# A change to a kernel

A Trainium2 kernel in raw Bass. Each change is traced through the code before it is run; then its result is given, and at the end why.

## The inputs

From the reference program:

~~~python
D_MODEL = 1024
BATCH = 1
SEQ = 256
DEPTH = 2
GRID_W = 64
CTX_LEN = 256
N_MIXERS = 2
EXPAND = 2
D_INNER = EXPAND * D_MODEL
HG_HEAD_DIM = 128
HG_HEADS = D_INNER // HG_HEAD_DIM
HG_CHUNK = 32
N_HG_LAYERS = (DEPTH + 1) // 2
MLA_NOPE_DIM = 128
MLA_ROPE_DIM = 64
MLA_V_DIM = 128
MLA_HEADS = D_INNER // MLA_V_DIM
MLA_Q_RANK = D_MODEL // 4
MLA_KV_RANK = D_MODEL // 8
MLA_SCALE = (MLA_NOPE_DIM + MLA_ROPE_DIM) ** -0.5
N_MLA_LAYERS = DEPTH // 2
ROPE_THETA = 10000.0
ROPE_AXIS_DIM = MLA_ROPE_DIM // 2
Q_BLOCK = 128
NORM_EPS = 1e-6
N_Q_HEADS = 8
N_KV_HEADS = 2
HEAD_DIM = 64
Q_PER_KV = N_Q_HEADS // N_KV_HEADS
ATTN_WIDTH = N_Q_HEADS * HEAD_DIM
KV_WIDTH = N_KV_HEADS * HEAD_DIM
WINDOW = 128
BLOCK = 128
ROPE_BASE = 10000.0
POOL_GROUPS = 4
POOL_GROUP_DIM = 64
POOL_WIDTH = POOL_GROUPS * POOL_GROUP_DIM
POOL_WINDOWS = (2, 4, 8, 16)
FOURIER_GROUPS = 4
FOURIER_GROUP_DIM = 64
FOURIER_WIDTH = FOURIER_GROUPS * FOURIER_GROUP_DIM
N_BRANCHES = 3
D_FF = 2816
def setup_inputs(seed=0):
    out = dict(first_inputs(seed))
    for name, value in second_inputs(seed + 1).items():
        if name != "x":
            out[name + "_2"] = value
    return out
def setup_inputs(seed=0):
    import zlib
    import numpy as np
    out = dict(_drawn_inputs(seed))
    spreads = {}
    factors = {'mla_qa_norm': 2.774,
     'ctx_2': 4.292,
     'norm_mix_2': 8.0,
     'norm_ffn_2': 8.0,
     'attn_sink_2': 8.0,
     'pool_scale_2': 8.0}
    for name, (base, spread) in spreads.items():
        noise = np.random.default_rng([zlib.crc32(name.encode()), seed]).standard_normal(out[name].shape)
        drawn = base * np.exp(spread * noise) if base else spread * noise
        out[name] = __import__('jax').numpy.asarray(drawn.astype(out[name].dtype))
    for name, factor in factors.items():
        out[name] = (out[name] * factor).astype(out[name].dtype)
    return out
~~~

## The kernel

This version passes the check below. Parts that the changes do not touch are left out, as marked.

~~~python
import concourse.bass as bass
from concourse import mybir
from contextlib import ExitStack, contextmanager
import numpy as np
D = 1024
KT = D // 128
CTX = 256
LAT = 256
T = CTX + LAT
NG = T // 128
EPS = 1e-6
HG_HEADS = 16
# ... lines 13 to 24 left out
def wait_apart(eng, sem, value):
    if not isinstance(value, int):
        reg = eng.to_reg(value)
        eng.wait_ge(sem, 1)
        eng.wait_ge(sem, reg)
        return
    eng.wait_ge(sem, value)
def raised(n):
    return n + 1
class Steps:
    def __init__(self, eng, sem):
        self.eng, self.sem, self.n = eng, sem, 0
    def mark(self, ins):
        self.n = self.n + 1
        ins.then_inc(self.sem, 1)
    def settle(self):
        self.eng.wait_ge(self.sem, self.n)
# ... lines 42 to 45 left out
    def loop(self, first, end, per):
        base = self.n
        with self.eng.Fori(first, end) as i:
            self.n = base + (i - first) * per
            yield i
            if self.max_of(self.n) != base + (end - 1 - first) * per + per:
                raise ValueError(f"a turn links {self.max_of(self.n) - base - (end - 1 - first) * per} steps")
        self.n = base + (end - first) * per
# ... lines 54 to 56 left out
class Ring:
    WORDS = 12288
    def __init__(self, mem, loaded, used):
        self.mem, self.loaded, self.used = mem, loaded, used
        self.stages, self.count, self.loads = {}, 0, [0] * len(loaded)
        self.last = []
    def stage(self, name, slots, words, turns, parts):
        need = []
        for j in range(slots):
            lo, hi = j * words, (j + 1) * words
            need.append(max([n + 1 for a, b, s, n in self.last if (a < hi and lo < b) or s == j], default=0))
        self.stages[name] = dict(slots=slots, words=words, turns=turns, parts=parts, first=self.count,
                                 loads=list(self.loads), need=need)
        for j in range(slots):
            self.last.append((j * words, (j + 1) * words, j, self.count + slots * (turns - 1) + j))
            self.loads[j] += 16 * parts[j] * turns
        self.count += slots * turns
        if slots * words > self.WORDS:
            raise ValueError("the slots do not fit")
    def slot(self, name, j):
        w = self.stages[name]["words"]
        return self.mem[:, j * w:(j + 1) * w]
    def wait_loaded(self, eng, name, j, turn):
        s = self.stages[name]
        eng.wait_ge(self.loaded[j], s["loads"][j] + 16 * s["parts"][j] * (turn + 1))
    def fill(self, sp, name, copies):
        s = self.stages[name]
        def turn_of(t, first):
            for j in range(s["slots"]):
                need = s["need"][j] if first else s["first"] + s["slots"] * (t - 1) + j + 1
                if not first or need:
                    wait_apart(sp, self.used, need)
                for dst, src in copies(j, t):
                    sp.dma_start(dst, src).then_inc(self.loaded[j], 16)
        turn_of(0, True)
        if s["turns"] > 1:
            with sp.Fori(1, s["turns"]) as t:
                turn_of(t, False)
def build(nc, w, const, out):
    F32, I32 = mybir.dt.float32, mybir.dt.int32
    ALU, ACT, AX = mybir.AluOpType, mybir.ActivationFunctionType, mybir.AxisListType.X
    V, S, PE = nc.vector, nc.scalar, nc.tensor
    ctx = ExitStack()
    with ctx:
        def sb(name, words, dt=F32):
            return ctx.enter_context(nc.sbuf_tensor(name, [128, words], dt))[:, :]
        def sem(name):
            return ctx.enter_context(nc.semaphore(name))
        ps = ctx.enter_context(nc.psum_tensor("ps", [128, 8, 512], F32))[:, :, :]
        STAT = 7
        def view(ap, *dims, at=0):
            return bass.AP(ap.tensor, ap.offset + at, [list(ap.ap[0])] + [list(d) for d in dims])
        xT = sb("xT", KT * T).rearrange("p (k t) -> p k t", k=KT)
        hT = sb("hT", KT * T).rearrange("p (k t) -> p k t", k=KT)
        ring_mem = sb("ring_mem", Ring.WORDS)
        ident = sb("ident", 128)
        ones = sb("ones1024", 128)
        VEC = 520
        vecs = sb("vecs", VEC)
        COND, PRE, POST, MIX, FFN, FINAL, OG, QAG, KVG, PSC, ADAB, MODB, CONV = (
            0, 32, 48, 64, 80, 96, 104, 105, 107, 108, 112, 160, 256)
        sil = sb("sil", 32)
# ... lines 119 to 125 left out
        ARENA = 29100
        arena = sb("arena", ARENA)
        class Place:
            def __init__(self, at=0):
                self.at = at
            def __call__(self, words):
                a, self.at = self.at, self.at + words
                if self.at > ARENA:
                    raise ValueError(f"the arena is {self.at - ARENA} words short")
                return arena[:, a:a + words]
# ... lines 136 to 141 stand in the diff
        k_st = at(2 * PC).rearrange("p (d c) -> p d c", d=2)
        q_st = at(PC)
        v_st = at(NG * 256).rearrange("p (g c) -> p g c", g=NG)
        sg = at(2 * T).rearrange("p (b t) -> p b t", b=2)
        Qw, Kw, Tw = at(2 * PC), at(2 * PC), at(2 * PC)
        k_sum = at(PC)
        A_w = at(PC).rearrange("p (u t) -> p u t", u=UNITS)
# ... lines 149 to 203 left out
        acc = at(4 * T).rearrange("p (b t) -> p b t", b=4)
        sgf = at(2 * T).rearrange("p (b t) -> p b t", b=2)
        o_out = arena[:, 0:2 * D].rearrange("p (g d) -> p g d", g=2)
        loaded = [sem(f"slot{j}_loaded") for j in range(6)]
        strips_used = sem("strips_used")
        x_loaded, ctx2_loaded, vec_loaded, tab_loaded, msk_loaded = sem("x_loaded"), sem("ctx2_loaded"), sem("vec_loaded"), sem("tab_loaded"), sem("msk_loaded")
        dve_step, act_step, pool_step = sem("dve_step"), sem("act_step"), sem("pool_step")
# ... lines 211 to 216 stand in the diff
            sem("squared"), sem("stat_summed"), sem("root_ready"), sem("normed"), sem("h_ready"))
        proj_full, act_freed, dve_freed, sig_ready = sem("proj_full"), sem("act_freed"), sem("dve_freed"), sem("sig_ready")
        kc_ready = sem("kc_ready")
        unpacked, moved, lv_full, lv_free, merged = (
            sem("unpacked"), sem("moved"), sem("lv_full"), sem("lv_free"), sem("merged"))
        kt_full, kt_free, st_full, st_ready, o_full, o_squared, ms_full, rt_ready, o_ready = (
            sem("kt_full"), sem("kt_free"), sem("st_full"), sem("st_ready"), sem("o_full"), sem("o_squared"),
            sem("ms_full"), sem("rt_ready"), sem("o_ready"))
        y_kept, x_added = sem("y_kept"), sem("x_added")
        mp_full, mp_act_kept, mp_dve_kept, rot_full, z_signed, z_kept = (
            sem("mp_full"), sem("mp_act_kept"), sem("mp_dve_kept"), sem("rot_full"), sem("z_signed"), sem("z_kept"))
        s_full, s_max, s_exp, p_ready, pt_full, pt_kept, pv_full, pv_kept = (
            sem("s_full"), sem("s_max"), sem("s_exp"), sem("p_ready"), sem("pt_full"), sem("pt_kept"), sem("pv_full"),
            sem("pv_kept"))
        in_full, in_act_kept, in_dve_kept, qj_ready, k_turned = (
            sem("in_full"), sem("in_act_kept"), sem("in_dve_kept"), sem("qj_ready"), sem("k_turned"))
        br_full, br_act_kept, br_dve_kept = sem("br_full"), sem("br_act_kept"), sem("br_dve_kept")
        mg_full, gates_ready, mg_read, y_ready, out_full = (
            sem("mg_full"), sem("gates_ready"), sem("mg_read"), sem("y_ready"), sem("out_full"))
# ... lines 236 to 242 stand in the diff
        ring.stage("mla_z", 4, 2048, 2, [1] * 4)
        ring.stage("mla_b", 2, 1280, PAIRS // 2, [5, 5])
        ring.stage("mla_out", 4, 2048, 2, [1] * 4)
        for l in range(2):
            ring.stage(f"in{l}", 5, 2048, 1, [1, 4, 4, 1, 1])
            ring.stage(f"merge{l}", 4, 2048, 4, [1, 1, 1, 4])
            ring.stage(f"out{l}", 4, 2048, 1, [1] * 4)
            ring.stage(f"up{l}", 2, 2048, FT // 2, [2] * 2)
            ring.stage(f"down{l}", 4, FT * 128, 2, [1] * 4)
        NORMS = [("hg_pre", 8), ("hg_post", 8), ("mla_pre", 8), ("qa", 2), ("kva", 1), ("mla_post", 8),
                 ("mix0", 8), ("ffn0", 8), ("mix1", 8), ("ffn1", 8), ("final", 8)]
        norm_no = {name: n for n, (name, _) in enumerate(NORMS)}
        sq_base = {name: sum(k for _, k in NORMS[:n]) for n, (name, _) in enumerate(NORMS)}
        HNORMS = [("hg_pre", 2), ("mla_pre", 2), ("mix0", 2), ("ffn0", 2), ("mix1", 2), ("ffn1", 1)]
        h_no = {name: n for n, (name, _) in enumerate(HNORMS)}
        h_base = {name: 8 * sum(p for _, p in HNORMS[:n]) for n, (name, _) in enumerate(HNORMS)}
        h_end = {name: h_base[name] + 8 * p for name, p in HNORMS}
        def norm_scalar(act, name, src, sq, n, between=lambda: None):
            k_n = dict(NORMS)[name]
            for k in range(k_n):
                S.activation(sq(k), src(k), ACT.Square).then_inc(squared, 1)
            between()
            act.wait_ge(stat_summed, norm_no[name] + 1)
            if norm_no[name]:
                act.wait_ge(normed, sq_base[name])
            S.activation(root[:, 0:n], ps[:, STAT, 0:n], ACT.Sqrt, bias=eps, scale=8.0 / k_n).then_inc(root_ready, 1)
        def norm_tensor(pe, name, sq, ones_, n):
            k_n = dict(NORMS)[name]
            if norm_no[name]:
                pe.wait_ge(root_ready, norm_no[name])
            for k in range(k_n):
                pe.wait_ge(squared, sq_base[name] + k + 1)
                mm = PE.matmul(ps[:, STAT, 0:n], ones_, sq(k), start=k == 0, stop=k == k_n - 1)
            mm.then_inc(stat_summed, 1)
# ... lines 277 to 281 left out
        def normed_vector(name, src, c0, c1):
            for k in range(8):
                V.tensor_tensor(hT[:, k, c0:c1], src(k), rstd[:, 0:c1 - c0], ALU.mult).then_inc(normed, 1)
        MOD_COLS = 1024
        def mod_tiles(i, s):
            if isinstance(i, int) and i == 0:
                return ("ada_w", 0, 2) if s == 0 else ("ada_w", 1, 0)
            if isinstance(i, int) and i == PAIRS - 1:
                return ("ada_w", 1, 1 + s)
# ... lines 291 to 295 left out
        def mod_keep_scalar(act, number, bank, full, count):
            act.wait_ge(full, count)
            if not (isinstance(number, int) and number == 0):
                act.wait_ge(mod_turned, number)
            S.activation(mod_rows, bank[:, 0:256], ACT.Copy).then_inc(rows_kept, 1)
        def mod_turn_tensor(pe, number, bank):
            pe.wait_ge(rows_kept, number + 1)
            for c in range(2):
                mm = PE.transpose(bank[:, 256 + c * 128:256 + c * 128 + 128], mod_rows[:, c * 128:c * 128 + 128], ident)
            mm.then_inc(mod_turned, 1)
        def mod_add_vector(dve, number, bank, dst, group, bias):
            dve.wait_ge(mod_turned, number + 1)
            V.tensor_tensor(view(dst, (4, 4), (2, 2), (1, 2), at=group * 16), view(bank, (32, 4), (128, 2), (1, 2), at=256),
                            view(vecs, (2, 4), (1, 2), (0, 2), at=group * 8 + bias), ALU.add).then_inc(mod_ready, 1)
        def mod_half_tensor(pe, bank, cond, half, wm):
            for k in range(half * 4, half * 4 + 4):
                for c in range(4):
                    mm = PE.matmul(bank[c * 32:c * 32 + 32, 0:256], sil_cols[:, cond * 16 + 2 * k:cond * 16 + 2 * k + 32],
                                   wm[:, k % 4, c * 256:c * 256 + 256], start=k == 0, stop=k == 7)
            return mm
        def mod_target(name, l):
            return (mod_a if name == "ada_w" else mod_b)[l], (ADAB + 24 * l if name == "ada_w" else MODB + 48 * l)
        def modulate_scalar(act, name, shift, halves):
            act.wait_ge(coef_ready, h_no[name] + 1)
            for k in range(8):
                act.wait_ge(normed, sq_base[name] + k + 1)
                for c in halves:
                    cols = slice(c * 256, c * 256 + 256)
                    S.activation(hT[:, k, cols], hT[:, k, cols], ACT.Identity, scale=coef[:, k, c:c + 1],
# ... lines 325 to 327 left out
        rows = lambda ap: ap.rearrange("(k p) -> k p", p=128)
        rows2 = lambda ap: ap.rearrange("l (k p) -> (l k) p", p=128)
        VROWS = (112, 48, 96, 88, 88, 88)
        conv = w["conv_w_2"].rearrange("l c (k p) -> (l c k) p", p=128)
        VSRC = [((0, 0, 8), rows(w["c_ctx"])), ((0, 8, 16), rows2(w["c"])), ((0, 16, 24), rows(w["c_ctx_2"])),
                ((0, 24, 32), rows2(w["c_2"])), ((0, 32, 48), rows2(w["norm_pre"])), ((0, 48, 64), rows2(w["norm_post"])),
                ((0, 64, 80), rows2(w["norm_mix_2"])), ((0, 80, 96), rows2(w["norm_ffn_2"])), ((0, 96, 104), rows(w["norm_final_2"])),
                ((0, 104, 105), w["hg_o_norm"]), ((0, 105, 107), rows2(w["mla_qa_norm"])), ((0, 107, 108), w["mla_kva_norm"]),
                ((0, 108, 112), rows2(w["pool_scale_2"])), ((1, 0, 48), rows2(w["ada_b"])), ((2, 0, 96), rows2(w["b_mod_2"]))]
        VSRC += [((3 + n, 0, 88), conv[88 * n:88 * n + 88, :]) for n in range(3)]
# ... lines 338 to 343 stand in the diff
        masks_i = masks.bitcast(I32).rearrange("p (l t) -> p l t", l=LEVELS)
        block = ctx.enter_context(nc.Block())
        wk = {n: w[n].rearrange("l (k p) n -> l p k n", p=128) for n in
              ("ada_w", "hg_w_in", "hg_w_out", "mla_w_in", "mla_w_qb", "mla_w_kvb", "mla_w_out", "w_mod_2", "w_in_2",
               "w_br_pool_2", "w_br_four_2", "w_out_2", "w_up_2", "w_down_2")}
        def strip(name, j, k):
            return ring.slot(name, j).rearrange("p (k n) -> p k n", k=k)
        HG_ORDER = (2, 3, 0, 4, 1)
        @block.sync
        def _(sp):
            sp.dma_start(x_in[:, 0:2, :], w["ctx"][0].rearrange("(g p) d -> p g d", p=128)).then_inc(x_loaded, 16)
            sp.dma_start(x_in[:, 2:4, :], w["x"][0].rearrange("(g p) d -> p g d", p=128)).then_inc(x_loaded, 16)
# ... lines 356 to 362 stand in the diff
                             ).then_inc(loaded[j], 16)
            def mod_load(i, h):
# ... lines 365 to 374 stand in the diff
                    if h < 3:
                        mod_load(i, h + 1)
                    else:
                        strip_load(i, 4)
                    if not last:
                        wait_apart(sp, strips_used, i * 5 + (hg_first + h + 1))
                        strip_load(i + 1, h)
            hg_turn_loads(0)
            sp.wait_ge(strips_used, hg_first + 5)
            mod_load(1, 0)
            with sp.Fori(1, PAIRS - 2) as i:
                hg_turn_loads(i)
                wait_apart(sp, strips_used, i * 5 + (hg_first + 5))
                mod_load(i + 1, 0)
            hg_turn_loads(PAIRS - 2)
            sp.wait_ge(strips_used, (PAIRS - 2) * 5 + (hg_first + 5))
            mod_load(PAIRS - 1, 0)
            hg_turn_loads(PAIRS - 1, True)
            ring.fill(sp, "hg_out", lambda j, t: [(strip("hg_out", j, 16), wk["hg_w_out"][0][:, :, bass.ds(t * 512 + j * 128, 128)])])
            mw = wk["mla_w_in"][0]
            ring.fill(sp, "mla_a", lambda j, t: [(strip("mla_a", 0, 8), mw[:, :, 0:256])] if j == 0 else
                      [(strip("mla_a", 1, 8)[:, :, 0:192], mw[:, :, 256:448]),
                       (strip("mla_a", 1, 8)[:, :, 192:256], mw[:, :, 384:448])])
            ring.fill(sp, "mla_z", lambda j, t: [(strip("mla_z", j, 8), mw[:, :, bass.ds(t * 1024 + j * 256 + 448, 256)])])
            def mla_b(j, t):
# ... lines 400 to 403 left out
                for k in range(2):
                    src = wk["mla_w_qb"][0][:, k, bass.ds(pair * (2 * QB_W), 2 * QB_W)].rearrange("p (h c) -> p h c", h=2)
                    out_ += [(nope[:, k], src[:, :, 0:128]), (rope[:, k], src[:, :, 128:192])]
                return out_ + [(ring.slot("mla_b", j)[:, 768:1280], wk["mla_w_kvb"][0][:, 0, bass.ds(pair * (2 * KVB_W), 2 * KVB_W)])]
            ring.fill(sp, "mla_b", mla_b)
            ring.fill(sp, "mla_out", lambda j, t: [(strip("mla_out", j, 16), wk["mla_w_out"][0][:, :, bass.ds(t * 512 + j * 128, 128)])])
            for l in range(2):
                def w_in(j, t):
                    s = strip(f"in{l}", j, 8)
                    if j not in (1, 2):
                        return [(s, wk["w_in_2"][l][:, :, j * 256:j * 256 + 256])]
                    s = s.rearrange("p k (n h c) -> p k n h c", n=2, h=2)
                    return [(s[:, :, n, h, :], wk["w_in_2"][l][:, :, 256 + h * 256 + j * 128 - 128 + n * 64:][:, :, 0:64])
                            for n in range(2) for h in range(2)]
                ring.fill(sp, f"in{l}", w_in)
                def merge(j, t):
                    if j < 3:
                        return [(strip(f"merge{l}", j, 8), wk["w_in_2"][l][:, :, bass.ds(t * 256 + (1280 + j * 1024), 256)])]
                    s = strip(f"merge{l}", 3, 8)
                    cols = bass.ds(t * 256, 256)
                    a = w["w_br_attn_2"][l].rearrange("(h j p) n -> h p j n", h=2, p=64)
                    return [(s[0:64, 0:4, :], a[0][:, :, cols]), (s[64:128, 0:4, :], a[1][:, :, cols]),
                            (s[:, 4:6, :], wk["w_br_pool_2"][l][:, :, cols]), (s[:, 6:8, :], wk["w_br_four_2"][l][:, :, cols])]
                ring.fill(sp, f"merge{l}", merge)
                ring.fill(sp, f"out{l}", lambda j, t: [(strip(f"out{l}", j, 8), wk["w_out_2"][l][:, :, j * 256:j * 256 + 256])])
                ring.fill(sp, f"up{l}", lambda j, t: [
                    (strip(f"up{l}", j, 8)[:, :, 0:128], wk["w_up_2"][l][:, :, bass.ds((t * 2 + j) * 128, 128)]),
                    (strip(f"up{l}", j, 8)[:, :, 128:256], wk["w_up_2"][l][:, :, bass.ds((t * 2 + j) * 128 + D_FF, 128)])])
                ring.fill(sp, f"down{l}", lambda j, t: [(strip(f"down{l}", j, FT), wk["w_down_2"][l][:, :, bass.ds(t * 512 + j * 128, 128)])])
            for g in range(4):
                sp.wait_ge(out_kept, g + 1)
            sp.dma_start(out[0].rearrange("(g p) d -> p g d", p=128), o_out).then_inc(out_stored, 16)
            sp.wait_ge(out_stored, 16)
        def wait_h(pe, name, k):
            pe.wait_ge(h_ready, h_base[name] + dict(HNORMS)[name] * (k + 1))
        def strip_used(mm):
            mm.then_inc(strips_used, 1)
        def comb(buf, h, u=None):
            n = (PC if u is None else 128) // (2 * h)
# ... lines 443 to 455 stand in the diff
                name, l, group = mod_tiles(i, h // 2)
                if h == 0 and not (isinstance(i, int) and i == 0):
                    pe.wait_ge(mod_ready, i * 2 + 2)
                if h == 2 and not (isinstance(i, int) and i == 0):
                    pe.wait_ge(o_ready, raised(i * 2 - 2))
                pe.wait_ge(mod_loaded, i * 64 + (h * 16 + 16))
                mm = mod_half_tensor(pe, mod_bank(h // 2), 0 if name == "ada_w" else 1, h % 2, mod_mem)
# ... lines 463 to 466 left out
        def hg_project_tensor(pe, i, idx):
# ... lines 468 to 481 left out
            bank = ps[:, idx % 2, :]
            wj = strip("hg_in", j, 8)
            if j < 4:
                for k in range(8):
                    if first_turn and idx == 0:
                        wait_h(pe, "hg_pre", k)
                    mm = PE.matmul(bank, wj[:, k, m * 128:m * 128 + 128], hT[:, k, :], start=k == 0, stop=k == 7)
                if m == 1:
                    strip_used(mm)
                    return
                mm.then_inc(proj_full, 1)
            else:
                for g in range(2):
                    tok = (2 * m + g) * 128
                    for k in range(8):
                        mm = PE.matmul(bank[:, g * 256:g * 256 + 256], hT[:, k, tok:tok + 128], wj[:, k, :],
                                       start=k == 0, stop=k == 7)
                if m == 1:
                    strip_used(mm)
                    return
                mm.then_inc(proj_full, 1)
        def wait_projected(eng, i, idx):
            if idx % 2:
                eng.wait_ge(strips_used, ring.stages["hg_in"]["first"] + i * 5 + (idx + 1) // 2)
# ... lines 506 to 566 left out
        def hg_mean_tensor(pe, i):
            for hd in range(2):
                pe.wait_ge(o_squared, i * 2 + hd + 1)
                PE.matmul(ps[:, MSB[hd], :], ones, o_sq[:, hd, :], start=True, stop=True).then_inc(ms_full, 1)
# ... lines 571 to 582 left out
        def outer_tensor(pe, name, src, n, kts, freed, freed_base, ready, done=()):
            def turn(t, reused):
                for j in range(4):
# ... lines 586 to 589 left out
                    wj = strip(name, j, kts)
# ... lines 591 to 599 left out
        def wait_strip(eng, name, j, t):
            s = ring.stages[name]
            eng.wait_ge(strips_used, t * s["slots"] + (s["first"] + j + 1))
        def mla_in_tensor(pe):
            ring.wait_loaded(pe, "mla_a", 0, 0)
            wj = strip("mla_a", 0, 8)
# ... lines 606 to 613 left out
            wj = strip("mla_a", 1, 8)
# ... lines 615 to 618 left out
            with pe.Fori(0, 2) as t:
                for j in range(4):
                    ring.wait_loaded(pe, "mla_z", j, t)
                    pe.wait_ge(z_kept, raised(t * 4 + max(j - 1, 0)))
                    wj = strip("mla_z", j, 8)
# ... lines 624 to 634 left out
        def mla_project_tensor(pe, p, j, t):
# ... lines 636 to 639 left out
            first = isinstance(p, int) and p == 0
# ... lines 641 to 708 left out
        def in_tensor(pe, l):
# ... lines 710 to 714 left out
            wj = strip(name, 0, 8)
# ... lines 716 to 725 left out
            for j in range(4):
                if j == 2:
                    ring.wait_loaded(pe, name, 2, 0)
                wj = strip(name, 1 + j // 2, 8)
# ... lines 730 to 736 left out
            for s, first_bank in ((3, 6), (4, 0)):
# ... lines 738 to 741 left out
                wj = strip(name, s, 8)
# ... lines 743 to 792 left out
        def branches_tensor(pe, l):
# ... lines 794 to 805 left out
            for ct in range(2):
                for s in seqs:
                    bank = 2 + n
# ... lines 809 to 826 left out
        def merge_tensor(pe, l):
# ... lines 828 to 831 left out
            with pe.Fori(0, 4) as t:
                for m in range(2):
                    for j in range(3):
# ... lines 835 to 838 left out
                        wj = strip(name, j, 8)
                        for k in range(8):
                            mm = PE.matmul(ps[:, j, 0:n], wj[:, k, m * 128:m * 128 + 128], hT[:, k, c0:T], start=k == 0, stop=k == 7)
                        if m == 0:
                            mm.then_inc(mg_full, 1)
                        else:
                            strip_used(mm)
# ... lines 846 to 848 left out
                    wj = strip(name, 3, 8)
                    for j, (k0, k1) in enumerate(((0, 4), (4, 6), (6, 8))):
                        for k in range(k0, k1):
                            mm = PE.matmul(ps[:, 3 + j, 0:n], wj[:, k, m * 128:m * 128 + 128], brT[:, k, c0:T],
# ... lines 853 to 855 left out
                strip_used(mm)
        def wait_merge(eng, l, t, m, bank):
            if m == 1 and bank in (0, 1, 2, 5):
                wait_strip(eng, f"merge{l}", min(bank, 3), t)
            else:
                eng.wait_ge(mg_full, t * 8 + (32 * l + (4 if m else 1) + bank))
        def out_tensor(pe, l):
            n, c0 = T - CTX * l, CTX * l
            pe.wait_ge(gates_ready, raised(24 * l + 24))
            for j in range(4):
                ring.wait_loaded(pe, f"out{l}", j, 0)
                wj = strip(f"out{l}", j, 8)
                for m in range(2):
                    for k in range(8):
                        if j == 0 and m == 0:
                            pe.wait_ge(y_ready, raised(8 * l + k + 1))
                        mm = PE.matmul(ps[:, 2 * j + m, 0:n], wj[:, k, m * 128:m * 128 + 128], yT[:, k, c0:T],
# ... lines 873 to 875 left out
                strip_used(mm)
        def up_tensor(pe, l):
            n, c0 = T - CTX * l, CTX * l
            name = f"up{l}"
            def turn(t, reused):
                for j in range(2):
# ... lines 882 to 884 left out
                    wj = strip(name, j, 8)
                    for m in range(2):
                        for k in range(8):
                            if not reused and j == 0 and m == 0:
                                wait_h(pe, f"ffn{l}", k)
                            mm = PE.matmul(ps[:, 2 * j + m, 0:n], wj[:, k, m * 128:m * 128 + 128], hT[:, k, c0:T],
                                           start=k == 0, stop=k == 7)
                    strip_used(mm)
            turn(0, False)
            with pe.Fori(1, FT // 2) as t:
                turn(t, True)
        XB = dict(hg_out=0, mla_out=8, out0=16, down0=24, out1=32, down1=40)
# ... lines 897 to 909 stand in the diff
                    pe.wait_ge(x_copied, k - 3)
# ... lines 911 to 921 stand in the diff
            for idx in range(10):
                hg_project_tensor(pe, 0, idx)
                hg_mods_tensor(pe, 0, idx)
            def hg_turn_all(i):
                for idx in range(10):
                    hg_project_tensor(pe, i, idx)
                    if idx in (7, 9):
# ... lines 929 to 937 left out
            for idx in range(10):
                hg_core_after(pe, PAIRS - 1, idx)
                for j, k in early[4 * idx:4 * idx + 4]:
# ... lines 941 to 944 left out
                    PE.matmul(ps[:, j, :], strip("hg_out", j, 16)[:, k, :], oz[:, k, :], start=k == 0, stop=False)
# ... lines 946 to 949 left out
            norm_tensor(pe, "hg_post", lambda k: oz[:, k, :], ones, T)
            norm_tensor(pe, "mla_pre", lambda k: hT[:, k, :], ones, T)
# ... lines 952 to 955 left out
            for k in range(KT):
                for g in range(2):
                    mm = PE.transpose(ps[:, 4 + k // 2, (k % 2) * 256 + g * 128:(k % 2) * 256 + g * 128 + 128],
                                      ctx2_in[:, g, k * 128:k * 128 + 128], ident)
# ... lines 960 to 962 left out
            pe.wait_ge(x_copied, KT + 4)
            norm_tensor(pe, "mla_post", lambda k: ozm[:, k, :], ones, LAT)
            for l in range(2):
                n, c0 = T - CTX * l, CTX * l
                norm_tensor(pe, f"mix{l}", lambda k: hT[:, k, :], ones, T)
# ... lines 968 to 972 left out
                norm_tensor(pe, f"ffn{l}", lambda k: hT[:, k, 0:n], ones, n)
# ... lines 974 to 977 left out
            norm_tensor(pe, "final", lambda k: hT[:, k, 0:LAT], ones, LAT)
            pe.wait_ge(h_ready, FINAL_READY)
            for k in range(KT):
                for g in range(2):
                    mm = PE.transpose(ps[:, k // 2, (k % 2) * 256 + g * 128:(k % 2) * 256 + g * 128 + 128],
                                      hT[:, k, g * 128:g * 128 + 128], ident)
                if k % 2:
                    mm.then_inc(o_turned, 1)
        def hg_project_scalar(act, i, idx):
            wait_projected(act, i, idx)
            bank = ps[:, idx % 2, :]
            m = idx % 2
            first_turn = isinstance(i, int) and i == 0
            if idx < 4:
# ... lines 992 to 995 left out
                S.activation(f_st[:, d, m * T:m * T + T], bank, ACT.Sigmoid)
                S.activation(k_st[:, d, m * T:m * T + T], bank, ACT.Sigmoid, scale=-1.0).then_inc(act_freed, 1)
            elif idx < 8:
# ... lines 999 to 1002 left out
                S.activation(sg[:, m, :], bank, ACT.Sigmoid).then_inc(sig_ready, 1)
            else:
                S.activation(v_st[:, 2 * m:2 * m + 2, :], bank, ACT.Copy).then_inc(act_freed, 1)
        def hg_keys_scalar(act, i, term):
# ... lines 1007 to 1011 left out
            S.activation(view(K_c, (2 * h, PC // (2 * h)), (h, 2), (1, h)), comb(Kw, h), ACT.Copy).then_inc(kc_ready, 1)
# ... lines 1013 to 1016 left out
        def hg_turn_scalar(act, i):
            for n in range(4):
                act.wait_ge(kt_full, i * 4 + n + 1)
                d, half = divmod(n, 2)
                S.activation(kTw[:, d, half * 4:half * 4 + 4, :], ps[:, KTB[n % 2], :], ACT.Copy).then_inc(kt_free, 1)
        def hg_mean_scalar(act, i):
            for hd in range(2):
                act.wait_ge(o_full, raised(i * 2 + hd + 1))
                S.activation(o_sq[:, hd, :], ps[:, OB[hd], :], ACT.Square).then_inc(o_squared, 1)
            for hd in range(2):
                act.wait_ge(ms_full, i * 2 + hd + 1)
                S.activation(hg_root[hd], ps[:, MSB[hd], :], ACT.Sqrt, bias=eps, scale=8.0).then_inc(rt_ready, 1)
        hg_root = (root, rstd)
        def y_scalar(act, name, n, base_):
            with act.Fori(0, 2) as t:
                for j in range(4):
                    wait_strip(act, name, j, t)
                    S.activation(view(hT, (1, n), at=t * (4 * T) + j * T), ps[:, j, 0:n], ACT.Copy).then_inc(y_kept, 1)
        def mla_scalar(act):
            with act.Fori(0, 2) as t:
                for j in range(4):
                    wait_strip(act, "mla_z", j, t)
                    act.wait_ge(z_kept, raised(t * 4 + max(j - 1, 0)))
                    S.activation(sgm[:, j % 2, :], ps[:, 3 + j % 2, :], ACT.Sigmoid).then_inc(z_signed, 1)
# ... lines 1041 to 1043 left out
            def query_keep(p):
                act.wait_ge(mp_full, p * 5 + 1)
                S.activation(qn.rearrange("p h t -> p (h t)"), ps[:, 4, :], ACT.Copy).then_inc(mp_act_kept, 1)
            def keys_keep(p):
                for hd in range(2):
                    act.wait_ge(mp_full, p * 5 + 3 + hd)
                    S.activation(kn[:, hd, :], ps[:, 6 + hd, :], ACT.Copy).then_inc(mp_act_kept, 1)
# ... lines 1051 to 1071 left out
        def in_scalar(act, l):
# ... lines 1073 to 1075 left out
            S.activation(kb, ps[:, 0, :], ACT.Copy).then_inc(in_act_kept, 1)
            for j in range(4):
# ... lines 1078 to 1081 left out
                S.activation(q_raw[:, j, 0:T - c0], ps[:, 2 + j, 0:T - c0], ACT.Copy).then_inc(in_act_kept, 1)
        def attend_scalar(act, l):
# ... lines 1084 to 1087 left out
            with act.Fori(0, 4) as j:
                def exp(c):
# ... lines 1090 to 1092 left out
                    S.activation(sc[:, c % 4, 0:nk], sc[:, c % 4, 0:nk], ACT.Exp, bias=stb[:, c % 4, 1:2],
                                 accum_out=stb[:, c % 4, 2:3])
                    S.activation(stb[:, c % 4, 3:4], sink[:, bass.ds(j + (l * 8 + h2 * 4), 1)], ACT.Exp,
                                 bias=stb[:, c % 4, 1:2]).then_inc(s_exp, 1)
                def keep(c):
# ... lines 1098 to 1102 left out
                    S.activation(PTb[:, 0:kgs, (g % 2) * 128:(g % 2) * 128 + 128],
# ... lines 1104 to 1113 left out
                S.activation(view(brT, (1, T - CTX * l), at=j * T + CTX * l), ps[:, 7, CTX * l:T], ACT.Copy).then_inc(pv_kept, 1)
        def branches_scalar(act, l):
            b = base(l)
            ns = 2 - l
            for gp in range(2):
                act.wait_ge(br_full, b["br"] + 2 + 2 * ns + gp + 1)
                S.activation(brT[:, 4 + gp, l * 256:T], ps[:, gp, l * 256:T], ACT.Identity,
                             scale=vecs[:, PSC + 2 * l + gp:PSC + 2 * l + gp + 1]).then_inc(br_act_kept, 1)
            for ct in range(2):
                act.wait_ge(br_full, b["br"] + 4 + 2 * ns + ns * (ct + 1))
                S.activation(brT[:, 6 + ct, l * 256:T], ps[:, 6 + ct, l * 256:T], ACT.Copy).then_inc(br_act_kept, 1)
        def merge_scalar(act, l):
            n = T - CTX * l
            with act.Fori(0, 4) as t:
                for m in range(2):
                    act.wait_ge(mg_read, raised(t * 2 + (m + 8 * l)))
                    for j in range(3):
                        wait_merge(act, l, t, m, j)
                        S.activation(gts[:, j, 0:n], ps[:, j, 0:n], ACT.Sigmoid).then_inc(gates_ready, 1)
        def up_scalar(act, l):
            n = T - CTX * l
            def tap(k, f, part):
                return vecs[:, bass.ds(f + (CONV + (l * 3 + k) * 44 + part * FT), 1)]
            with act.Fori(0, FT // 2) as t:
                for j in range(2):
# ... lines 1139 to 1142 left out
                    for part in range(2):
                        S.activation(acc[:, 2 * j + part, 0:n], ps[:, 2 * j + part, 0:n], ACT.Identity,
                                     scale=tap(1, f, part)).then_inc(tap_ready, 1)
                for j in range(2):
                    f = t * 2 + j
                    act.wait_ge(conv_ready, f + (FT * l + 1))
                    S.activation(sgf[:, j, 0:n], acc[:, 2 * j + 1, 0:n], ACT.Sigmoid).then_inc(sf_ready, 1)
        @block.scalar
        def _(act):
            for rows, src in VSRC[0::2]:
                tile_, r0, r1 = rows
                act.dma_start(v_in[tile_][r0:r1, :], src).then_inc(vec_loaded, 16)
# ... lines 1155 to 1166 stand in the diff
                hg_mods_scalar(act, 0, idx)
                hg_project_scalar(act, 0, idx)
            def hg_turn_all(i):
                for idx in range(10):
                    if idx < LEVELS:
                        hg_keys_scalar(act, i - 1, idx + 1)
# ... lines 1173 to 1186 left out
            norm_scalar(act, "hg_post", lambda k: hT[:, k, :], lambda k: oz[:, k, :], T)
            act.wait_ge(x_added, 8)
            norm_scalar(act, "mla_pre", xcol, lambda k: hT[:, k, :], T)
# ... lines 1190 to 1193 left out
            norm_scalar(act, "mla_post", lambda k: hT[:, k, 0:LAT], lambda k: ozm[:, k, :], LAT)
            for l in range(2):
                n, c0 = T - CTX * l, CTX * l
                act.wait_ge(x_added, 16 + 16 * l)
                act.wait_ge(x_copied, KT + 4)
                norm_scalar(act, f"mix{l}", xcol, lambda k: hT[:, k, :], T)
# ... lines 1200 to 1205 left out
                norm_scalar(act, f"ffn{l}", lambda k: xT[:, k, c0:T], lambda k: hT[:, k, 0:n], n)
# ... lines 1207 to 1209 left out
            norm_scalar(act, "final", lambda k: xT[:, k, CTX:T], lambda k: hT[:, k, 0:LAT], LAT)
            for k in range(8):
                act.wait_ge(normed, sq_base["final"] + k + 1)
                S.activation(hT[:, k, 0:LAT], hT[:, k, 0:LAT], ACT.Identity, scale=vecs[:, FINAL + k:FINAL + k + 1]).then_inc(h_ready, 1)
        def hg_unpack_vector(dve, st, i):
            first = isinstance(i, int) and i == 0
            if not first:
# ... lines 1217 to 1222 left out
            if not first:
# ... lines 1224 to 1263 left out
        def hg_gate_vector(dve, i, idx):
# ... lines 1265 to 1267 left out
            bank = ps[:, idx % 2, :]
            if idx < 6:
                if idx == 4 and not first_turn:
                    dve.wait_ge(lv_full, i * 16 - 14)
                V.tensor_tensor(q_st[:, m * T:m * T + T], bank, sg[:, m, :], ALU.mult).then_inc(dve_freed, 1)
            else:
                V.tensor_tensor(view(oz, (1, T), at=(i * 2 + m) * T), bank, sg[:, m, :], ALU.mult).then_inc(dve_freed, 1)
# ... lines 1275 to 1277 left out
        def hg_read_vector(dve, st, i):
            for hd in range(2):
                zs = view(oz, (1, T), at=(i * 2 + hd) * T)
                st.link(V.tensor_tensor(o_tmp[:, hd, :], ps[:, OB[hd], :], zs, ALU.mult))
                V.scalar_tensor_tensor(zs, o_tmp[:, hd, :], vecs[:, OG:OG + 1], hg_root[hd], ALU.mult, ALU.mult).then_inc(o_ready, 1)
        def post_vector(dve, st, name, gate, gain, c0, n):
            st.link(V.tensor_tensor(coef, gate, view(gain, (1, 8), (0, 2)), ALU.mult))
            norm_vector(dve, st, name, n)
            for k in range(8):
                V.tensor_tensor(hT[:, k, 0:n], hT[:, k, 0:n], rstd[:, 0:n], ALU.mult).then_inc(normed, 1)
# ... lines 1288 to 1303 left out
        def mla_vector(dve, st):
# ... lines 1305 to 1319 left out
            V.scalar_tensor_tensor(kva, kva, vecs[:, KVG:KVG + 1], rstd, ALU.mult, ALU.mult).then_inc(normed, 1)
# ... lines 1321 to 1359 left out
        def in_vector(dve, st, l):
# ... lines 1361 to 1363 left out
            for s, buf, bank in ((3, ub, 6), (4, fb, 0)):
                for n in range(2 - l):
# ... lines 1366 to 1370 left out
                    V.tensor_copy(buf[:, g:g + 2, :], ps[:, bank + n, :]).then_inc(in_dve_kept, 1)
# ... lines 1372 to 1441 left out
        def add_gated(k, bank, gate, l):
            for c in range(l, 2):
                cols = view(xT, (1, 256), at=k * T + c * 256)
                ins = V.scalar_tensor_tensor(cols, ps[:, bank, (c - l) * 256:(c - l) * 256 + 256],
# ... lines 1446 to 1456 left out
        def up_vector(dve, st, l):
            n, ns = T - CTX * l, 2 - l
            def tap(k, f, part):
                return vecs[:, bass.ds(f + (CONV + (l * 3 + k) * 44 + part * FT), 1)]
# ... lines 1461 to 1483 left out
                    add_gated(t * 4 + j, j, lambda k, c: view(mod_b[l], (1, 1), at=(k + 40) * 2 + c), l)
        @block.vector
        def _(dve):
            st = Steps(dve, dve_step)
            V.memset(ones, 1.0 / 1024)
            V.memset(eps, EPS)
            for n, raised_sem in enumerate((rt_ready, o_ready, z_kept, pt_kept, pv_kept, gates_ready, mg_read, y_ready, hid_ready, o_full)):
# ... lines 1491 to 1510 stand in the diff
            normed_vector("hg_pre", xcol, 0, T)
            mod_add_vector(dve, 0, ps[:, 4, :], mod_a[0], 0, ADAB)
            mod_add_vector(dve, 1, ps[:, 5, :], mod_a[0], 1, ADAB)
            dve.wait_ge(mod_ready, 2)
            modulate_coef(st, mod_a[0][:, 8:16, :], vecs[:, PRE:PRE + 8])
            for idx in range(4, 8):
                if idx == 5:
# ... lines 1518 to 1521 left out
            def core(i, gates, first=False):
                hg_scores_vector(dve, st, i, 0)
                for term in range(1, 8):
                    hg_scores_vector(dve, st, i, term)
                    if gates and not first and term <= 2:
# ... lines 1527 to 1530 left out
                    if not first and term == (3 if gates else 1):
# ... lines 1532 to 1549 left out
            dve.wait_ge(h_ready, h_end["hg_pre"])
            post_vector(dve, st, "hg_post", mod_a[0][:, 16:24, :], vecs[:, POST:POST + 8], 0, T)
            norm_vector(dve, st, "mla_pre", T)
            normed_vector("mla_pre", xcol, 0, T)
            dve.wait_ge(mod_ready, 18)
            dve.wait_ge(x_added, 8)
            modulate_coef(st, mod_a[1][:, 8:16, :], vecs[:, PRE + 8:PRE + 16])
            mla_vector(dve, st)
            for n in range(4):
                dve.wait_ge(x_turned, KT + n + 1)
                V.tensor_copy(xT[:, 2 * n:2 * n + 2, 0:CTX], ps[:, 4 + n, :].rearrange("p (k t) -> p k t", k=2)).then_inc(x_copied, 1)
            dve.wait_ge(h_ready, h_end["mla_pre"])
            post_vector(dve, st, "mla_post", mod_a[1][:, 16:24, :], vecs[:, POST + 8:POST + 16], CTX, LAT)
            for l in range(2):
                n, c0 = T - CTX * l, CTX * l
                def mix_coef():
                    dve.wait_ge(x_added, 16 + 16 * l)
                    modulate_coef(st, mod_b[l][:, 8:16, :], vecs[:, MIX + 8 * l:MIX + 8 * l + 8])
# ... lines 1568 to 1570 left out
                normed_vector(f"mix{l}", xcol, 0, T)
# ... lines 1572 to 1579 left out
                modulate_coef(st, mod_b[l][:, 32:40, :], vecs[:, FFN + 8 * l:FFN + 8 * l + 8])
                norm_vector(dve, st, f"ffn{l}", n)
                normed_vector(f"ffn{l}", lambda k: xT[:, k, c0:T], c0, T)
# ... lines 1583 to 1585 left out
            normed_vector("final", lambda k: xT[:, k, CTX:T], 0, LAT)
# ... lines 1587 to 1598 left out
        def _(pool):
            pool.dma_start(ident, const["ident"]).then_inc(tab_loaded, 16)
# ... lines 1601 to 1615 left out
def tables():
# ... lines 1617 to 1624 left out
    row, col = np.floor(pos / 64).astype(f), (pos % 64).astype(f)
# ... lines 1626 to 1685 left out
~~~

## The check

Each version is built for the chip and then run in the instruction-level simulator with its race detector on. The run must end, and the outputs must be finite and agree with the reference within bounds. A version can fail by a data race, a semaphore race, a deadlock, NaN or inf, wrong values, a read of memory that it has not written, or a refusal by the build. The simulator fills memory that was never written with NaN and refuses most reads of bytes that still belong to an earlier tile.

## Change 1, to the kernel above

~~~diff
--- before.py
+++ after.py
@@ -136,6 +136,7 @@
         at = Place()
         x_in = at(4 * D).rearrange("p (g d) -> p g d", g=4)
         v_in = [at(128) for _ in range(6)]
+        ada1_at = 8192
         at = Place()
         oz = at(HG_HEADS * T).rearrange("p (h t) -> p h t", h=HG_HEADS)
         f_st = at(2 * PC).rearrange("p (d c) -> p d c", d=2)
@@ -211,6 +212,7 @@
         vec_turned, vec_ready, x_turned, x_copied = sem("vec_turned"), sem("vec_ready"), sem("x_turned"), sem("x_copied")
         rows_kept, mod_turned, coef_ready = sem("rows_kept"), sem("mod_turned"), sem("coef_ready")
         mod_loaded, mod_used = sem("mod_loaded"), sem("mod_used")
+        ada1_loaded, ada1_summed = [sem(f"ada1_loaded{j}") for j in range(4)], sem("ada1_summed")
         sig_c, sil_ready = sem("sig_c"), sem("sil_ready")
         mod_ready = sem("mod_ready")
         squared, stat_summed, root_ready, normed, h_ready = (
@@ -236,7 +238,7 @@
         tap_ready, conv_ready, sf_ready, hid_ready = sem("tap_ready"), sem("conv_ready"), sem("sf_ready"), sem("hid_ready")
         o_turned, out_kept, out_stored = sem("o_turned"), sem("out_kept"), sem("out_stored")
         ring = Ring(ring_mem, loaded, strips_used)
-        ring.stage("ada0", 4, 2048, 2, [1] * 4)
+        ring.stage("ada0", 4, 2048, 1, [1] * 4)
         ring.stage("hg_in", 5, 2048, PAIRS, [1] * 5)
         ring.stage("hg_out", 4, 2048, 2, [1] * 4)
         ring.stage("mla_a", 2, 2048, 1, [1, 2])
@@ -338,6 +340,7 @@
         N_VEC = len(VSRC) + 1
         eps = sb("eps", 1)
         mod_rows = sb("mod_rows", 256)
+        ada1_mem = arena[:, ada1_at:ada1_at + 8192].rearrange("p (k n) -> p k n", k=8)
         mod_mem = ring_mem[:, 8192:12288].rearrange("p (k n) -> p k n", k=4)
         raise_at = sb("raise_at", 10)
         K_c = sb("K_c", 1024)
@@ -356,7 +359,9 @@
             for rows, src in VSRC[1::2]:
                 tile_, r0, r1 = rows
                 sp.dma_start(v_in[tile_][r0:r1, :], src).then_inc(vec_loaded, 16)
-            ring.fill(sp, "ada0", lambda j, t: [(strip("ada0", j, 2), wk["ada_w"][0][:, 2 * j:2 * j + 2, bass.ds(t * 1024, 1024)])])
+            ring.fill(sp, "ada0", lambda j, t: [(strip("ada0", j, 2), wk["ada_w"][0][:, 2 * j:2 * j + 2, 0:1024])])
+            for j in range(4):
+                sp.dma_start(ada1_mem[:, 2 * j:2 * j + 2, :], wk["ada_w"][0][:, 2 * j:2 * j + 2, 1024:2048]).then_inc(ada1_loaded[j], 16)
             hg_first = ring.stages["hg_in"]["first"]
             def strip_load(i, j):
                 sp.dma_start(strip("hg_in", j, 8), wk["hg_w_in"][0][:, :, bass.ds(i * 256 + HG_ORDER[j] * 2048, 256)]
@@ -365,10 +370,11 @@
                 name, l, group = mod_tiles(i, h // 2)
                 k0 = h % 2 * 4
                 sp.dma_start(mod_mem, wk[name][l][:, k0:k0 + 4, bass.ds(group * MOD_COLS, MOD_COLS)]).then_inc(mod_loaded, 16)
-            mod_load(0, 0)
             for j in range(4):
                 sp.wait_ge(strips_used, ring.stages["hg_in"]["need"][j])
                 strip_load(0, j)
+                if j == 0:
+                    mod_load(0, 0)
             def hg_turn_loads(i, last=False):
                 for h in range(4):
                     wait_apart(sp, mod_used, i * 4 + (h + 1))
@@ -443,13 +449,20 @@
             return view(buf, (2 * h, n), (PC + h, 2), (1, h), at=0 if u is None else u * 128)
         def ada_group_tensor(pe, t):
             for j in range(4):
-                ring.wait_loaded(pe, "ada0", j, t)
-                wj = strip("ada0", j, 2)
+                if t == 0:
+                    ring.wait_loaded(pe, "ada0", j, 0)
+                    wj = strip("ada0", j, 2)
+                else:
+                    pe.wait_ge(ada1_loaded[j], 16)
+                    wj = ada1_mem[:, 2 * j:2 * j + 2, :]
                 for k in range(2 * j, 2 * j + 2):
                     for c in range(4):
                         mm = PE.matmul(ps[c * 32:c * 32 + 32, 4 + t, 0:256], sil_cols[:, 2 * k:2 * k + 32], wj[:, k % 2, c * 256:c * 256 + 256],
                                        start=k == 0, stop=k == 7)
-                strip_used(mm)
+                if t == 0:
+                    strip_used(mm)
+            if t == 1:
+                mm.then_inc(ada1_summed, 1)
         def hg_mods_tensor(pe, i, idx):
             if idx in (0, 2, 4, 6):
                 h = idx // 2
@@ -897,13 +910,6 @@
         @block.tensor
         def _(pe):
             pe.wait_ge(tab_loaded, 16)
-            pe.wait_ge(vec_loaded, 16 * N_VEC)
-            at_ = 0
-            for n, rows in enumerate(VROWS):
-                bank, col = (6, at_) if n < 5 else (7, 0)
-                mm = PE.transpose(ps[:, bank, col:col + rows], v_in[n][0:rows, :], ident[0:rows, 0:rows])
-                at_ += rows
-            mm.then_inc(vec_turned, 1)
             pe.wait_ge(x_loaded, 32)
             for k in range(KT):
                 if k >= 4:
@@ -911,11 +917,18 @@
                 for g in range(NG):
                     mm = PE.transpose(ps[:, k % 4, g * 128:g * 128 + 128], x_in[:, g, k * 128:k * 128 + 128], ident)
                 mm.then_inc(x_turned, 1)
+            pe.wait_ge(vec_loaded, 16 * N_VEC)
+            at_ = 0
+            for n, rows in enumerate(VROWS):
+                bank, col = (6, at_) if n < 5 else (4, 0)
+                mm = PE.transpose(ps[:, bank, col:col + rows], v_in[n][0:rows, :], ident[0:rows, 0:rows])
+                at_ += rows
+            mm.then_inc(vec_turned, 1)
+            norm_tensor(pe, "hg_pre", lambda k: hT[:, k, :], ones, T)
             pe.wait_ge(sil_ready, 1)
             ada_group_tensor(pe, 0)
-            norm_tensor(pe, "hg_pre", lambda k: hT[:, k, :], ones, T)
+            ada_group_tensor(pe, 1)
             mod_turn_tensor(pe, 0, ps[:, 4, :])
-            ada_group_tensor(pe, 1)
             mod_turn_tensor(pe, 1, ps[:, 5, :])
             pe.wait_ge(x_copied, KT)
             pe.wait_ge(mod_ready, 2)
@@ -1155,12 +1168,16 @@
             act.dma_start(sink, bass.AP(w["attn_sink_2"].tensor, 0, [[0, 128], [1, 16]])).then_inc(vec_loaded, 16)
             def first_rows():
                 mod_keep_scalar(act, 0, ps[:, 4, :], strips_used, ring.stages["ada0"]["first"] + 4)
-            act.wait_ge(vec_ready, 1)
-            S.activation(sil, vecs[:, 0:32], ACT.Sigmoid).then_inc(sig_c, 1)
+            def conditions():
+                act.wait_ge(vec_ready, 1)
+                S.activation(sil, vecs[:, 0:32], ACT.Sigmoid).then_inc(sig_c, 1)
+            def x_column(k):
+                act.wait_ge(x_copied, k + 1)
+                return xT[:, k, :]
             xcol = lambda k: xT[:, k, :]
-            act.wait_ge(x_copied, KT)
-            norm_scalar(act, "hg_pre", xcol, lambda k: hT[:, k, :], T, first_rows)
-            mod_keep_scalar(act, 1, ps[:, 5, :], strips_used, ring.stages["ada0"]["first"] + 8)
+            norm_scalar(act, "hg_pre", x_column, lambda k: hT[:, k, :], T, conditions)
+            first_rows()
+            mod_keep_scalar(act, 1, ps[:, 5, :], ada1_summed, 1)
             modulate_scalar(act, "hg_pre", mod_a[0], (0, 1))
             act.wait_ge(vec_loaded, 16 * N_VEC)
             for idx in range(10):
@@ -1491,20 +1508,18 @@
                 V.memset(raise_at[:, n:n + 1], 0.0).then_inc(raised_sem, 1)
             V.memset(sil_cols[:, 32:64], 0.0)
             dve.wait_ge(vec_loaded, 16 * N_VEC)
-            dve.wait_ge(vec_turned, 1)
-            V.tensor_copy(vecs[:, 0:432], ps[:, 6, 0:432])
-            V.tensor_copy(vecs[:, 432:520], ps[:, 7, 0:88]).then_inc(vec_ready, 1)
             def columns_in(k):
                 dve.wait_ge(x_turned, k + 1)
                 V.tensor_copy(xT[:, k, :], ps[:, k % 4, :]).then_inc(x_copied, 1)
-            for k in range(3):
+            for k in range(KT):
                 columns_in(k)
+            dve.wait_ge(vec_turned, 1)
+            V.tensor_copy(vecs[:, 0:432], ps[:, 6, 0:432])
+            V.tensor_copy(vecs[:, 432:520], ps[:, 4, 0:88]).then_inc(vec_ready, 1)
             dve.wait_ge(sig_c, 1)
             dve.wait_ge(vec_ready, 1)
             V.tensor_tensor(view(sil_cols, (16, 2), (1, 2), (2, 8)), view(sil, (16, 2), (8, 2), (1, 8)),
                             view(vecs, (16, 2), (8, 2), (1, 8)), ALU.mult).then_inc(sil_ready, 1)
-            for k in range(3, KT):
-                columns_in(k)
             dve.wait_ge(msk_loaded, 16)
             xcol = lambda k: xT[:, k, :]
             norm_vector(dve, st, "hg_pre", T)
~~~

### Trace

1. The diff, hunk by hunk.
 - `ada1_at = 8192`: an arena offset.
 - Semaphores `ada1_loaded` (four) and `ada1_summed`.
 - `ring.stage("ada0", ...)`: turns go from 2 to 1.
 - `ada1_mem`: arena words 8192 to 16384, viewed as 8 by 1024.
 - SP: `ada0` loads columns 0:1024 to the ring, and four DMAs bring 1024:2048 into `ada1_mem`.
 - SP: `mod_load(0, 0)` moves behind `strip_load(0, 0)`.
 - `ada_group_tensor`: group 1 reads `ada1_mem`.
 - PE: vector transposes follow the x transposes; the sixth goes to bank 4 instead of 7; `norm_tensor` precedes both ada groups, which precede both turns.
 - ACT: squares wait per column; the sigmoid is the `between`; `first_rows` follows.
 - DVE: all x columns are copied before the vectors.

2. Arena overlap. `x_in` takes 0 to 4096 and the six `v_in` take 4096 to 4864, so the early DMAs do not meet `ada1_mem`. In the second place, `oz` takes 16*512 = 8192 words, ending at 8192. `q_st` is indexed `m * T:m * T + T` for m 0 and 1, and `K_c` is 1024 words covering PC positions, so PC is 1024. Then `f_st` is 8192..10240, `k_st` ..12288, `q_st` ..13312, `v_st` ..14336, `sg` ..15360, `Qw` ..17408. Thus `ada1_mem` covers these up to half of `Qw`; it ends at 16384, below 29100.

3. Can any of those be written while `ada1_mem` is live? `f_st`, `k_st`, `v_st` and `sg` are written by ACT in `hg_project_scalar`, which stands after `mod_keep_scalar(act, 1, ..., ada1_summed, 1)`. That semaphore is raised by the last matmul of group 1 (j=3, k=7, c=3). The TensorE skill page says matmuls start and complete in program order, so all reads are finished by then. `q_st` is written by DVE from a projected bank and `sg`; the projection needs `h_ready`, hence the modulated `hT`, hence `mod_ready` 2, hence PE past group 1. `Qw` depends on `q_st`. Pool lines 1601 to 1615 are left out; the printed part only loads `ident`. Closed for the printed lines.

4. Does PE read `ada1_mem` before it lands? Each j has its own semaphore, one DMA of +16, and `pe.wait_ge(ada1_loaded[j], 16)`. Slices `2*j:2*j+2` match on both sides, and `wj[:, k % 2, ...]` picks row k. Closed by a full count on an unshared semaphore.

5. Ring numbers. `ada0` now has count 4, so `hg_in` has `first` = 4. For slot j in 0..3 `need` is 0 + 4*0 + j + 1 = j+1; slot 4 (8192..10240) meets no `ada0` slot, so 0. PE raises `strips_used` only under `t == 0`, four times, so 4 is reached before any `hg_in` use. `first_rows` waits `first + 4` = 0+4 = 4, correct. `wait_projected`, `hg_turn_loads` and `wait_strip` take `first` from the stage. `loads` for `hg_in` is 16 per slot, so turn 0 waits for 32: one `ada0` DMA plus one strip. The strip DMA is issued only after `strips_used` j+1, behind PE's wait for 16, so the two counts cannot mix.

6. `mod_load(0, 0)` now waits behind `strips_used` 1. Does that starve anyone? PE's first `mod_loaded` wait is in `hg_mods_tensor`, after both ada groups. It writes 8192..12288 of the ring, which `ada0` does not use. The next mod load still waits on `mod_used`.

7. Is there a cycle in the new order?
 - DVE waits `vec_loaded`, issued by SP and ACT before any blocking wait on them; then it copies columns 0 to 7.
 - PE transposes k=0..3 freely into banks 0..3; k=4 waits `x_copied` 1, k=7 waits 4. DVE supplies them.
 - PE then transposes vectors, raising `vec_turned`, and enters `norm_tensor`, waiting `squared` 1..8. ACT's square k waits `x_copied` k+1, all from DVE with no dependence on PE's norm.
 - ACT's `conditions` waits `vec_ready` 1, from DVE after `vec_turned`. `sig_c` lets DVE raise `sil_ready`.
 - ACT waits `stat_summed` 1, which PE gives after square 7; then `root_ready`.
 - PE runs group 0 to strip count 4, group 1 to `ada1_summed` 1, then waits `rows_kept` 1 from `first_rows`; `mod_turned` 1 releases the second keep, `rows_kept` 2, `mod_turned` 2.
 - DVE's norm waits root, then the adds wait `mod_turned` 1 and 2.
 Every wait is met by an instruction already reachable.

8. Bank 4 now has an extra tenant. Columns 0..88 hold transposed rows, read by `V.tensor_copy(vecs[:, 432:520], ps[:, 4, 0:88])`, which raises `vec_ready`. Could group 0 write first? PE waits `sil_ready`, raised by a DVE instruction behind `vec_ready`. Group 0 begins each 32-partition quadrant with `start` at k=0, so nothing is added to old data. Rows: 112+48+96+88+88 = 432 in bank 6, and 88 for `n == 5`. Counts agree.

9. Bank collisions otherwise. The PSUM skill page forbids two engines in one bank and quadrant at once. While DVE reads 6 and 4, PE writes 7. ACT reads 7 after `stat_summed`, while PE writes 4. ACT reads 4 after strip count 4, while PE writes 5. PE turns bank 4 only after `rows_kept` 1; ACT reads bank 5 only after `ada1_summed`, while DVE reads bank 4 after `mod_turned` 1. PE turns bank 5 after `rows_kept` 2. None overlap.

10. `mod_rows` reuse: the second keep waits `mod_turned` 1, so PE has finished reading the first rows. The moved `norm_tensor` reads `ones`, memset by DVE before the columns; PE already waited on `x_copied`. ACT reads `eps` after `x_copied` too. `sil_cols[:, 2*k:2*k+32]` reaches column 46, inside the 64 that DVE wrote before `sil_ready`.

11. `x_column` issues its wait while the activation's argument is formed, ahead of the instruction. Removing the wait for `KT` leaves square k needing only column k, which its wait covers. `hT` is overwritten by `normed_vector` only after `norm_vector`, whose printed partner raises `root_ready` after `stat_summed`; the body of `norm_vector` is left out and unchanged.

12. Weighing: the riskiest new access is the DMA into arena 8192..16384 under `f_st` to `Qw`. It is closed by `mod_keep_scalar(act, 1, ps[:, 5, :], ada1_summed, 1)` standing before every ACT write there. No failure was found in the printed lines; the residual risk is an unseen Pool write to that range. The forecast is that the version passes.

Verdict before the run: it passes the check (chance of passing: 90 in 100).

### Result

The version passed the check.

## Why change 1 passed

A near version failed with a semaphore race:

~~~text
SemaphoreRace: PE (I-822) waits for semaphore $124 ada1_loaded >= 16, which can be met by SP (I-67) (incremented it to 16) and also by SP (I-70) (incremented it to 64): on hardware the wait may pass after either.
~~~

From that version to this one:

~~~diff
--- before.py
+++ after.py
@@ -213,5 +213,5 @@
         rows_kept, mod_turned, coef_ready = sem("rows_kept"), sem("mod_turned"), sem("coef_ready")
         mod_loaded, mod_used = sem("mod_loaded"), sem("mod_used")
-        ada1_loaded, ada1_summed = sem("ada1_loaded"), sem("ada1_summed")
+        ada1_loaded, ada1_summed = [sem(f"ada1_loaded{j}") for j in range(4)], sem("ada1_summed")
         sig_c, sil_ready = sem("sig_c"), sem("sil_ready")
         mod_ready = sem("mod_ready")
@@ -362,5 +362,5 @@
             ring.fill(sp, "ada0", lambda j, t: [(strip("ada0", j, 2), wk["ada_w"][0][:, 2 * j:2 * j + 2, 0:1024])])
             for j in range(4):
-                sp.dma_start(ada1_mem[:, 2 * j:2 * j + 2, :], wk["ada_w"][0][:, 2 * j:2 * j + 2, 1024:2048]).then_inc(ada1_loaded, 16)
+                sp.dma_start(ada1_mem[:, 2 * j:2 * j + 2, :], wk["ada_w"][0][:, 2 * j:2 * j + 2, 1024:2048]).then_inc(ada1_loaded[j], 16)
             hg_first = ring.stages["hg_in"]["first"]
             def strip_load(i, j):
@@ -454,5 +454,5 @@
                     wj = strip("ada0", j, 2)
                 else:
-                    pe.wait_ge(ada1_loaded, 16 * (j + 1))
+                    pe.wait_ge(ada1_loaded[j], 16)
                     wj = ada1_mem[:, 2 * j:2 * j + 2, :]
                 for k in range(2 * j, 2 * j + 2):
~~~

The easiest place to break is the arrival of the four `ada1_mem` pieces. SP issues four DMAs back to back, and PE consumes them piece by piece. The line that keeps this right is `[sem(f"ada1_loaded{j}") for j in range(4)]`, with `.then_inc(ada1_loaded[j], 16)` on the load and `pe.wait_ge(ada1_loaded[j], 16)` on PE: one DMA per semaphore, so 16 can only mean that this piece has landed.

The near version put all four on one `ada1_loaded` and waited `16 * (j + 1)`. Its message names PE's wait for 16, which SP's I-67 could meet (16) and also I-70 (64), likely the first and fourth of the four loads. All four were in flight on one semaphore and their increments could mix there, so 16 did not identify piece 0.

The rule comes from the message. The Trainium skill's DMA page supports it: with two DMAs in flight on one semaphore, early engine completions of the later one can fill the count of the earlier, and it advises one semaphore per in-flight slot.

The arena reuse holds separately: ACT's writes to `f_st` follow the wait on `ada1_summed`, raised by the last matmul of group 1.

The trace in hindsight. The forecast was right. Step 4 decided it: one DMA of 16 on each unshared semaphore, waited at 16. Recounted: the arena ranges, `hg_in` `first` 4, `need` 1 to 4 and 0, loaded count 32 for slots 0 to 3, 432 rows in bank 6 and 88 in bank 4 all agree with the code. Step 5 is false in one detail: `ada0` has no slot 4, so `loads` for slot 4 of `hg_in` is 0 and its turn 0 waits for 16, not 32; the forecast does not depend on it. Step 2 took PC = 1024 from indices; step 3 left Pool's omitted lines open; step 11 relied on the omitted body of `norm_vector`. The pass settles these doubts for the simulator only; a chip run is not run.

To carry over. When a change adds several DMAs in flight that a consumer takes piece by piece, check that each wait's count can be reached only by the DMA it means, as one semaphore per piece ensures.
